# A change to a kernel

A Trainium2 kernel in raw Bass. Each change is traced through the code before it is run; then its result is given, and at the end why.

## The inputs

From the reference program:

~~~python
D_MODEL = 1024
BATCH = 1
SEQ = 128
DEPTH = 1
DEC_BATCH = 1
DEC_SEQ = 512
PAST_LEN = 128
GRID_W = 64
EPS = 1e-6
FOURIER_GROUPS = 8
FOURIER_GROUP_DIM = 128
FOURIER_DIM = FOURIER_GROUPS * FOURIER_GROUP_DIM
D_INNER = 2 * D_MODEL
HEAD_DIM = 64
N_HEADS = D_INNER // HEAD_DIM
N_GROUPS = 4
HEADS_PER_GROUP = N_HEADS // N_GROUPS
D_STATE = 128
GN = N_GROUPS * D_STATE
CONV_DIM = D_INNER + 2 * GN
CONV_W = 5
CHUNK = 128
COL_Z = FOURIER_DIM
COL_XBC = COL_Z + D_INNER
COL_DT = COL_XBC + CONV_DIM
COL_GATE = COL_DT + 2 * N_HEADS
D_IN_PROJ = COL_GATE + 2 * D_MODEL
PEER_HEADS = 8
N_KEYS = 128
N_EXPERTS = N_KEYS * N_KEYS
D_KEY = 256
HALF_KEY = D_KEY // 2
TOPK = 16
TOKEN_BLOCK = 128
kernel_name = 'hybrid_fnet_ssd_peer_diffusion_step'
_drawn_inputs = setup_inputs
def setup_inputs(seed: int = 0) -> dict:
    key = jax.random.key(seed)
    ks = jax.random.split(key, 32)
    f32 = jnp.float32
    nrm = lambda k, shape, s: jax.random.normal(k, shape, f32) * s
    dt0 = jnp.exp(jax.random.uniform(ks[14], (DEPTH, 2, N_HEADS), f32, np.log(1e-3), np.log(1e-1)))
    return {
        'x_prompt': nrm(ks[0], (BATCH, SEQ, D_MODEL), 1.0),
        'x_sample': nrm(ks[1], (DEC_BATCH, DEC_SEQ, D_MODEL), 1.0),
        'state_ssd': nrm(ks[2], (DEC_BATCH, DEPTH, 2, N_HEADS, HEAD_DIM, D_STATE), 0.1),
        'c': nrm(ks[3], (DEC_BATCH, D_MODEL), 1.0),
        'c_ctx': nrm(ks[4], (D_MODEL,), 1.0),
        'w_ada': nrm(ks[5], (DEPTH, D_MODEL, 6 * D_MODEL), 0.3 * D_MODEL ** -0.5),
        'b_ada': nrm(ks[6], (DEPTH, 6 * D_MODEL), 0.02),
        'norm_mix_pre': 1.0 + nrm(ks[7], (DEPTH, D_MODEL), 0.02),
        'norm_mix_post': 1.0 + nrm(ks[8], (DEPTH, D_MODEL), 0.02),
        'norm_ffn_pre': 1.0 + nrm(ks[9], (DEPTH, D_MODEL), 0.02),
        'norm_ffn_post': 1.0 + nrm(ks[10], (DEPTH, D_MODEL), 0.02),
        'w_in': nrm(ks[11], (DEPTH, D_MODEL, D_IN_PROJ), D_MODEL ** -0.5),
        'w_conv': nrm(ks[12], (DEPTH, CONV_W, CONV_DIM), CONV_W ** -0.5),
        'b_conv': nrm(ks[13], (DEPTH, CONV_DIM), 0.02),
        'a_log': jnp.log(jax.random.uniform(ks[15], (DEPTH, 2, N_HEADS), f32, 1.0, 16.0)),
        'dt_bias': dt0 + jnp.log(-jnp.expm1(-dt0)),
        'd_skip': 1.0 + nrm(ks[16], (DEPTH, 2, N_HEADS), 0.1),
        'ssd_norm': 1.0 + nrm(ks[17], (DEPTH, D_INNER), 0.02),
        'w_fourier': nrm(ks[18], (DEPTH, FOURIER_DIM, D_MODEL), FOURIER_DIM ** -0.5),
        'w_ssd_out': nrm(ks[19], (DEPTH, D_INNER, D_MODEL), D_INNER ** -0.5),
        'w_out': nrm(ks[20], (DEPTH, D_MODEL, D_MODEL), D_MODEL ** -0.5),
        'peer_query': nrm(ks[21], (DEPTH, D_MODEL, PEER_HEADS * D_KEY), D_MODEL ** -0.5),
        'peer_sub_keys': nrm(ks[22], (DEPTH, PEER_HEADS, 2, N_KEYS, HALF_KEY), HALF_KEY ** -0.5),
        'peer_u': nrm(ks[23], (DEPTH, N_EXPERTS, D_MODEL), D_MODEL ** -0.5),
        'peer_v': nrm(ks[24], (DEPTH, N_EXPERTS, D_MODEL), D_MODEL ** -0.5),
    }
def setup_inputs(seed=0):
    import zlib
    import numpy as np
    out = dict(_drawn_inputs(seed))
    spreads = {}
    factors = {'state_ssd': 3.555,
     'norm_mix_post': 4.766,
     'norm_ffn_post': 8.0,
     'd_skip': 2.868,
     'ssd_norm': 4.597}
    for name, (base, spread) in spreads.items():
        noise = np.random.default_rng([zlib.crc32(name.encode()), seed]).standard_normal(out[name].shape)
        drawn = base * np.exp(spread * noise) if base else spread * noise
        out[name] = __import__('jax').numpy.asarray(drawn.astype(out[name].dtype))
    for name, factor in factors.items():
        out[name] = (out[name] * factor).astype(out[name].dtype)
    return out
~~~

## The kernel

This version passes the check below. Parts that the changes do not touch are left out, as marked.

~~~python
from contextlib import ExitStack, contextmanager
import numpy as np
import concourse.bass as bass
from concourse import mybir
from concourse.bass import ds
F32 = mybir.dt.float32
BF16 = mybir.dt.bfloat16
U32 = mybir.dt.uint32
I32 = mybir.dt.int32
ACT = mybir.ActivationFunctionType
ALU = mybir.AluOpType
AX = mybir.AxisListType
P = 128
D = 1024
KT = D // P
# ... lines 16 to 21 left out
DI = HEADS * HD
# ... lines 23 to 27 left out
D_IN = COL_GATE + 2 * D
PH, TOPK, NKEY = 8, 16, 128
# ... lines 30 to 88 left out
def gates_before():
    at, done, s = {}, 0, 0
    places = [(name, i) for name in WITH if name[:2] != "WO" for i in range(4)]
    for name, i in places + [(name, i) for i in range(4) for name in ("WO0", "WO1")]:
        at[name, i] = []
        while done >= TOPK * (s + 1):
            at[name, i].append(s)
            s += 1
        done += WITH[name][i]
    return at, s, done
GATES, GATES_DONE, STEPS_DONE = gates_before()
PICKS = PH * TOPK
APART, WHOLE = (1, 2), (3, 4)
GATHERED = 3 * PICKS
U_SLOT = [k % 4 for k in range(PICKS + 32)] + [2 + k % 4 for k in range(PICKS + 32, GATHERED)]
V_SLOT = [k % 4 for k in range(GATHERED)]
def turns(slots):
    seen, number, before = {}, [], []
    for k, slot in enumerate(slots):
        before.append(seen.get(slot, (0, None))[1])
        seen[slot] = (seen.get(slot, (0, None))[0] + 1, k)
        number.append(seen[slot][0])
# ... lines 111 to 113 left out
APART_LEAD = 40
ASTEPS = 2 * PICKS + APART_LEAD
CTX_BESIDE = (5, 5, 5, 5, 4, 4, 0, 0)
APART_BESIDE = (0, 0, 0, 0, 0, 4, 8, 8)
APART_TOP_BESIDE = {3: 0, 5: 1, 7: 2}
APART_TOP_AT = {16 * n - 9: n for n in range(3, 2 * PH)}
APART_EARLY = 20
SOFTMAX_AT = 8
# ... lines 122 to 128 stand in the diff
NSLOT = 6
BLOCKS = ([("u", i) for i in FIRST_ORDER]
          + [blk for i in SECOND_ORDER for blk in (("v", i), ("u", HALF + i))]
          + [("v", HALF + i) for i in SECOND_ORDER])
B_SLOT = ([n % NSLOT for n in range(HALF)] + [n % NSLOT for n in range(2 * HALF)] + [n % NSLOT for n in range(HALF)])
B_TURN, B_BEFORE = turns(B_SLOT)
B_NUMBER = {blk: n for n, blk in enumerate(BLOCKS)}
U_ORDER = FIRST_ORDER + [HALF + i for i in SECOND_ORDER]
S_NUMBER = {i: n for n, i in enumerate(U_ORDER)}
def after_step(n):
# ... lines 139 to 146 stand in the diff
        step = after_step(n)
# ... lines 148 to 163 stand in the diff
BESIDE = {2: 3, 5: 4, 8: 5}
THIRDS = (0, 3, 6, KT)
COPY_AT = {u + 1: i for u, i in BESIDE.items()}
CONV_AT = {2: 2, 4: 3, 7: 4}
SILU_AT = {1: 0, 2: 1, 3: 2, 5: 3, 8: 4}
# ... lines 169 to 177 left out
class Chain:
    def __init__(self, eng, sem):
        self.eng, self.sem, self.n, self.marks = eng, sem, 0, 0
    def __call__(self, ins, wait=None):
        ins.then_inc(self.sem, 1)
        self.n, self.marks = self.n + 1, self.marks + 1
        if wait:
            wait(self.eng, self.sem, self.n)
        else:
            self.eng.wait_ge(self.sem, self.n)
    @contextmanager
    def loop(self, count, steps):
        start, before = self.n, self.marks
# ... lines 191 to 195 left out
def layer_kernel(nc, a, outs):
    y_out, st_out = outs
    with ExitStack() as ctx:
        def sb(name, shape, dt=F32):
            return ctx.enter_context(nc.sbuf_tensor(name, shape, dt))
        def sem(name):
            return ctx.enter_context(nc.semaphore(name))
        bank = [ctx.enter_context(nc.psum_tensor(f"bank{i}", [P, 512], F32)) for i in range(8)]
# ... lines 204 to 222 left out
        KB = 256
        arena = sb("arena", [P, 200 * KB])
        def at(kb, n):
            o = int(kb * KB)
            assert o + n <= 200 * KB, (kb, n)
            return arena[:, o:o + n]
# ... lines 229 to 235 left out
        x0 = at(92, NT * D).rearrange("p (t c) -> p t c", t=NT)
        pos0 = at(112, 4 * D).rearrange("p (t c) -> p t c", t=4)
        adar = at(52, 6 * D)
# ... lines 239 to 254 left out
        Us = [at(kb, NT * 512).rearrange("p (t c) -> p t c", t=NT) for kb in (92, 119.5)]
# ... lines 256 to 263 left out
        yTl = [at(kb, 4 * LAT).rearrange("p (k t) -> p k t", k=4) for kb in (158, 54, 64, 74)]
        a_c = at(186, D)
        a_l = at(142, 4 * D).rearrange("p (t c) -> p t c", t=4)
# ... lines 267 to 270 left out
        mix_c, x1_c, h2c = at(127.25, D), at(110, D), at(114, D)
        mix_l = at(68, 4 * D).rearrange("p (t c) -> p t c", t=4)
        x1_l = at(0, 4 * D).rearrange("p (t c) -> p t c", t=4)
        pos1 = at(142, 4 * D).rearrange("p (t c) -> p t c", t=4)
        rows = [[at(kb, D) for kb in two] for two in ((92, 84), (96, 88), (106, 158), (131.25, 162))]
        h2Tc = at(102, KT * P).rearrange("p (k t) -> p k t", k=KT)
        h2a = at(178, 2 * D).rearrange("p (t c) -> p t c", t=2)
        h2Tp = [at(kb, KT * 2 * P).rearrange("p (k t) -> p k t", k=KT) for kb in (52, 150)]
# ... lines 279 to 302 left out
        score_a = [at(kb, 2 * P) for kb in (*range(142, 150), *range(158, 162), 127.25, 128.25, 129.25, 130.25)]
        urow = [at(kb, D) for kb in (92, 96, 190, 194, 110, 114)]
        vrow = [at(kb, D) for kb in (166, 170, 174, 186)]
        pv_c, pv_a = at(135.25, D), [at(16, D), at(178, D)]
        tables_c = [at(125.75 + 0.5 * i, PICKS) for i in range(3)]
        tables_a = [at(kb, 2 * PICKS) for kb in (198, 199, 108)]
# ... lines 309 to 316 stand in the diff
            first = PICKS
            got = tables_c[which][:, n:n + count] if n < first else tables_a[which][:, n - first:n - first + count]
            return got.bitcast(I32) if which == 0 else got
        IDX, DTAB, WTAB = range(3)
        scratch = at(118, 6 * KB)
# ... lines 322 to 335 left out
        iota = shp[:, 6, :]
        S = {}
        def s(name):
            if name not in S:
                S[name] = sem(name)
            return S[name]
        NAMES = ("consts_in x_in pos_in w_free tm_full tm_free tr_full tr_free cond_ready ada_rows ada_done coef_ready "
                 "identb_ready x_ready ssq1 var1 std1 xn_ready wdt_in dt_full nega v_ready softp dA_ready cs_full "
                 "tmc_ready exps_ready tabs_ready ch_full ch_free conv_done silu_done cb_full cb_done h0_in "
                 "xd_ready st_full st_free cst_out eb_ready dAg_ready e_full e_done m_done yo_full y_full csb_ready csT_full csT_ready "
                 "y_free xD_ready d1_full d1_act d1_dve d2_act d2_full d2_free chm_in posm_in gt_used "
# ... lines 347 to 359 stand in the diff
        def wait_alone(eng, semaphore, value):
            eng.wait_ge(semaphore, value)
            if not isinstance(value, int):
                eng.sem_inc(s("waited"), 1)
        @block.sync
        def _(sp):
# ... lines 366 to 414 left out
            def slot_free(n):
# ... lines 416 to 421 left out
                elif name[0] == "Q":
                    sp.wait_ge(s("fq_full"), 8 * int(name[1]) + 8)
                elif who == "l" and name[:2] == "WO":
# ... lines 425 to 427 left out
            def load_tail(who, name):
# ... lines 429 to 431 left out
                src = {"Z": lambda: win[:, :, COL_Z + 512 * j:COL_Z + 512 * j + 512],
                       "FO": lambda: wf[:, :, wide],
                       "GA": lambda: win[:, :, COL_GATE + 512 * j:COL_GATE + 512 * j + 512],
                       "GB": lambda: win[:, :, COL_GATE + D + 512 * j:COL_GATE + D + 512 * j + 512],
# ... lines 436 to 469 left out
            def block_free(n):
                before = B_BEFORE[n]
                if before is None:
# ... lines 473 to 475 left out
                kind, i = BLOCKS[before]
                if kind == "u":
                    sp.wait_ge(s("s_full"), S_NUMBER[i] + 1)
                else:
                    sp.wait_ge(s("av_done"), i + 1)
            def load_block(n):
                kind, i = BLOCKS[n]
# ... lines 483 to 494 stand in the diff
        def _(pe):
            for nm in ("y_full",):
                pe.nop().then_inc(s(nm), 1)
            mm = nc.tensor.matmul
# ... lines 499 to 502 left out
            def ada_rows(n, slot, first=False):
# ... lines 504 to 507 left out
                for k in range(KT):
                    last = mm(bank[slot][0:2, :], cond[:, k, :], w[:, k, :], start=(k == 0), stop=(k == KT - 1))
# ... lines 510 to 520 left out
            def transpose_unit(u, blocks, bk=None):
                if not isinstance(u, int) or u >= 2:
                    pe.wait_ge(s("tr_free"), u - 1)
                b = bank[5 + (u % 2 if bk is None else bk)]
# ... lines 525 to 532 left out
            def xbc_tile(g, i, thirds=(0, 1, 2)):
# ... lines 534 to 542 left out
                for k in ks:
                    mm(bank[2][:, :], w[:, k, c0:c0 + P], hT[:, k, P:TOK], start=(k == 0), stop=(k == KT - 1),
# ... lines 545 to 547 left out
                for k in range(KT):
                    last = mm(bank[3][:, 0:P], w[:, k, c0:c0 + P], hT[:, k, 0:P],
# ... lines 550 to 557 left out
            for t in range(NT):
                for k in range(KT):
                    last = mm(bank[7][:, 64 * t:64 * t + 64], hT[:, k, t * P:(t + 1) * P], wdt[:, k, :],
# ... lines 561 to 565 left out
            for d in range(2):
                mm(b7[:, :, 32 * d:32 * d + 32], tri[d], dA[:, :, 32 * d:32 * d + 32], start=True, stop=True)
            mm(bank[0][:, 0:320], ones, dA.rearrange("p t h -> p (t h)"), start=True, stop=True).then_inc(s("cs_full"), 1)
            pe.wait_ge(s("identb_ready"), 1)
            def fourier_tile(q):
# ... lines 571 to 578 left out
                for k in range(KT):
                    last = mm(bank[2 + q % 2][:, :], hT[:, k, t * P:(t + 1) * P], w[:, k, :],
# ... lines 581 to 585 left out
            def scan_group(g, overlap):
# ... lines 587 to 598 left out
                for c in range(NT):
                    b = bank[4][:, c * P:(c + 1) * P] if c < 4 else bank[7][:, 0:P]
                    last = mm(b, BT[:, c * P:(c + 1) * P], CT[:, c * P:(c + 1) * P], start=True, stop=True)
                last.then_inc(s("cb_full"), 1)
                pe.wait_ge(s("tr_free"), g * XB_UNITS + T_XB + 7)
                for k, (d, c) in enumerate(STATES):
# ... lines 605 to 609 left out
                    mm(bank[k % 2][:, :], Btok[:, c, :], xd[:, k, :], start=True, stop=True).then_inc(s("st_full"), 1)
# ... lines 611 to 748 left out
            for j in range(4):
# ... lines 750 to 754 left out
                for i in range(4):
                    for k in range(KT):
                        last = mm(bank[j % 2][:, i * P:(i + 1) * P], w[:, k, i * P:(i + 1) * P], h2Tc[:, k, :],
# ... lines 758 to 760 left out
            for q4 in range(4):
                pe.wait_ge(s("ch_free"), 6 * NG + q4 + 1)
                for i in range(4):
                    hi = 4 * q4 + i
                    last = mm(bank[(2, 3, 4, 7)[q4]][:, i * P:(i + 1) * P], qTc[:, hi, :], keys[:, hi, :],
# ... lines 766 to 798 left out
            def out_of_tile(t):
                for j in range(2):
# ... lines 801 to 804 left out
                    for k in range(KT):
                        last = mm(bank[q % 5][:, :], rows_of(k), w[:, k, :], start=(k == 0), stop=(k == KT - 1))
# ... lines 807 to 818 left out
            def queries(half, pair):
# ... lines 820 to 826 left out
                for k in range(KT):
                    last = mm(bank[n % 4][:, 0:2 * P], w[:, k, c0:c0 + P], h2Tp[1 - pair][:, k, :],
                              start=(k == 0), stop=(k == KT - 1))
                last.then_inc(s("fq_full"), 1)
            def scores(h):
                for pair in range(2):
# ... lines 833 to 835 left out
                    for t in range(2):
                        for i in range(2):
                            last = mm(bank[4 + (2 * h + pair) % 4][:, (2 * t + i) * P:(2 * t + i + 1) * P],
# ... lines 839 to 856 left out
            def s_block(i):
                n, number = S_NUMBER[i], B_NUMBER["u", i]
                pe.wait_ge(b_in[B_SLOT[number]], 16 * B_TURN[number])
                if n >= 2:
                    pe.wait_ge(s("s_out"), n - 1)
                ut = blocks[B_SLOT[number]].rearrange("p (k j) -> p k j", k=KT)
                for k in range(KT):
                    last = mm(bank[4 + n % 2][:, 0:2 * P], ut[:, k, :], h2Tp[1][:, k, :], start=(k == 0), stop=(k == KT - 1))
                last.then_inc(s("s_full"), 1)
            def turn_tables():
                pe.wait_ge(s("gw_done"), 1)
                for w, table in enumerate((ij_w[0], ij_w[1], d_w)):
                    for t in range(2):
# ... lines 870 to 888 stand in the diff
                        last = mm(bank[2 * t + half][:, :], Aw[:, i % HALF, t * P:t * P + P], v[:, 512 * half:512 * half + 512],
                                  start=(i == 0), stop=(i == NKEY - 1), skip_group_check=True)
                last.then_inc(s("av_done"), 1)
            pe.wait_ge(s("fs_out"), 2 * PH)
            for n, i in enumerate(FIRST_ORDER):
                s_block(i)
                if n == 58:
# ... lines 896 to 909 stand in the diff
        def _(act):
            A = nc.scalar.activation
            ch = Chain(act, s("act"))
            act.wait_ge(s("consts_in"), 16 * len(CONSTS))
            A(cond[:], cond[:], ACT.Silu).then_inc(s("cond_ready"), 1)
            A(hrow[:, 0, :], hrow[:, 0, :], ACT.Exp).then_inc(s("nega"), 1)
            def take_ada(n):
                act.wait_ge(s("w_free"), n + 1)
                A(adar[0:2, 512 * n:512 * n + 512], bank[n % 2][0:2, :], ACT.Copy).then_inc(s("ada_rows"), 1)
# ... lines 919 to 921 left out
            for t in range(NT):
                act.wait_ge(s("x_ready"), t) if t else act.wait_ge(s("x_in"), 16 * NT)
                A(sq[:, t * D:(t + 1) * D], x0[:, t, :], ACT.Square, accum_out=stat[:, t:t + 1]).then_inc(s("ssq1"), 1)
# ... lines 925 to 938 left out
            def into_cin(g, i):
# ... lines 940 to 942 left out
                A(cin[:, i % 2, 2:130], bank[3][:, 0:P], ACT.Copy)
                A(cin[:, i % 2, 134:646], bank[2][:, :], ACT.Copy).then_inc(s("ch_free"), 1)
# ... lines 945 to 957 left out
            def take_fourier(q):
# ... lines 959 to 962 left out
                A(Us[j][:, t, :], bank[2 + q % 2][:, :], ACT.Copy).then_inc(s("tm_free"), 1)
            def scan_exps(g, overlap):
# ... lines 965 to 973 left out
                A(cbT[:, 0:4, :], bank[4][:, :].rearrange("p (t c) -> p t c", t=4), ACT.Copy)
                A(cbT[:, 4, :], bank[7][:, 0:P], ACT.Copy).then_inc(s("cb_done"), 1)
# ... lines 976 to 1010 left out
            def square(n, src, col, dst=None):
                if n >= 3:
                    act.wait_ge(s("sq_done"), n - 2)
                A(dump[n % 2] if dst is None else dst, src, ACT.Square, accum_out=stat[:, col:col + 1]).then_inc(s("sq_done"), 1)
# ... lines 1015 to 1020 left out
            def take_so(who, name):
                for i, t in enumerate(TILES[who]):
# ... lines 1023 to 1025 left out
                    take(Q[who, name] + i, gt[:, n % 4, 0:256], ACT.Copy, 256, scale=stat[:, 30 + t:31 + t])
# ... lines 1027 to 1041 left out
            def gates(item):
                act.wait_ge(s("u_used"), (item + 1) * TOPK)
                if item >= PH:
                    e, g_ = entries(DTAB, item * TOPK, TOPK), entries(WTAB, item * TOPK, TOPK)
                    A(e, e, ACT.Exp, accum_out=esum_a[:, item - PH:item - PH + 1])
                    A(g_, g_, ACT.Gelu_apprx_tanh).then_inc(s("ge_done"), 1)
                    return
                if item:
                    act.wait_ge(s("w_done"), item)
                A(ex, entries(DTAB, item * TOPK, TOPK), ACT.Exp, accum_out=esum)
                A(ge, dots[item % 2], ACT.Gelu_apprx_tanh).then_inc(s("ge_done"), 1)
# ... lines 1053 to 1058 left out
            def take_odd(f):
# ... lines 1060 to 1062 left out
                A(odds[f % 2], bank[f % 2][:, EVEN:LAT], ACT.Copy).then_inc(s("d2_act"), 1)
            for f in range(KT):
# ... lines 1065 to 1067 left out
                A(Pq[:, f % 2, 0:LAT], bank[5 + f % 2][:, :], ACT.Copy).then_inc(s("d1_act"), 1)
# ... lines 1069 to 1092 left out
            for i, t in enumerate(LAT4):
                take(Q["l", "FO0"] + i, a_out(t, slice(0, 512)), ACT.Copy)
            for j in range(4):
                act.wait_ge(s("ch_full"), 6 * NG + j + 1)
                A(qTc[:, 4 * j:4 * j + 4, :], bank[j % 2][:, :].rearrange("p (i t) -> p i t", i=4),
                  ACT.Copy).then_inc(s("ch_free"), 1)
            for u in range(4):
                act.wait_ge(s("sc_full"), u + 1)
                A(score_c[:, 512 * u:512 * u + 512], bank[(2, 3, 4, 7)[u]][:, :], ACT.Copy).then_inc(s("sc_free"), 1)
            for i, t in enumerate(LAT4):
                between("l", "FO1", i)
                take(Q["l", "FO1"] + i, a_out(t, slice(512, 1024)), ACT.Copy)
# ... lines 1105 to 1118 left out
            act.wait_ge(s("topk_done"), PH)
# ... lines 1120 to 1127 left out
            def take_h2(n):
                t = WO_ORDER[n]
                for h in range(2):
                    u = T_HL + 2 * n + h
                    act.wait_ge(s("tr_full"), u + 1)
                    A(h2Tp[t // 2 - (t % 2 == 0)][:, 4 * h:4 * h + 4, (t + 1) % 2 * P:((t + 1) % 2 + 1) * P],
                      bank[5 + u % 2][:, :].rearrange("p (k t) -> p k t", k=4), ACT.Copy).then_inc(s("tr_free"), 1)
# ... lines 1135 to 1148 left out
            def take_queries(half, pairs=(0, 1)):
                for pair in pairs:
# ... lines 1151 to 1154 left out
                    A(qTl[n % 8], bank[n % 4][:, 0:2 * P], ACT.Copy).then_inc(s("fq_out"), 1)
            def take_scores(h):
                act.wait_ge(s("fs_full"), 2 * h + 1)
                A(score_w[:, :, 256 * h:256 * h + 256], bank[4 + (2 * h) % 4][:, :].rearrange("p (t n) -> p t n", t=2),
                  ACT.Copy).then_inc(s("fs_out"), 1)
                act.wait_ge(s("fs_full"), 2 * h + 2)
                for t in range(2):
                    last = A(score_a[PH * t + h], bank[4 + (2 * h + 1) % 4][:, 256 * t:256 * t + 256], ACT.Copy)
                last.then_inc(s("fs_out"), 1)
            def tile_norm(n, src, out):
                ch(A(out, src, ACT.Square, accum_out=pstat[:, n, 0:1]))
                A(pstat[:, n, 1:2], pstat[:, n, 0:1], ACT.Sqrt, bias=eps[:], scale=1.0 / D).then_inc(s("pv_done"), 1)
# ... lines 1167 to 1176 left out
            for half in range(2, 2 * PH):
# ... lines 1178 to 1180 left out
                if half == 8:
                    for item in late:
                        gates(item)
            take_scores(PH - 1)
            def take_s(n, i):
                act.wait_ge(s("s_full"), n + 1)
                if i >= HALF:
                    act.wait_ge(s("av_done"), i - HALF + 1)
                elif i == 32:
                    act.wait_ge(s("topw_done"), 2 * PH)
                elif i == 48:
                    act.wait_ge(s("u_used"), PICKS + 30)
                A(Aw[:, i % HALF, :], bank[4 + n % 2][:, 0:2 * P], ACT.Gelu_apprx_tanh).then_inc(s("s_out"), 1)
            for n, i in enumerate(FIRST_ORDER):
                take_s(n, i)
                if n == 30:
                    act.wait_ge(s("vc_used"), PICKS)
                    tile_norm(0, pv_c, h2c)
# ... lines 1199 to 1201 left out
                for item in APART_GATES.get(("first", n), []):
                    gates(item)
                if n == 54:
                    store(0, 1)
            act.wait_ge(s("tw_full"), 1)
# ... lines 1207 to 1236 stand in the diff
            tile_norm(2, pv_a[1], scratch[:, 0:D])
            store(2, 3)
            act.wait_ge(s("av_done"), NKEY)
            for t in range(2):
                for half in range(2):
                    last = A(scratch[:, 512 * half:512 * half + 512], bank[2 * t + half][:, :], ACT.Square,
# ... lines 1243 to 1246 left out
            for t in range(2):
                act.wait_ge(s("pv_done"), 4 + t)
                A(pstat[:, 3 + t, 3:4], pstat[:, 3 + t, 1:2], ACT.Sqrt, bias=eps[:], scale=1.0 / D).then_inc(s("pv_done"), 1)
# ... lines 1250 to 1252 left out
        def _(pool):
            TT = nc.gpsimd.tensor_tensor
            with pool.Fori(0, NG) as g:
# ... lines 1256 to 1258 left out
                for k, (d, c) in enumerate(STATES):
                    if k < 4:
                        wait_alone(pool, s("tr_free"), g * XB_UNITS + T_XB + TURN.index(c) + 1)
                    TT(xd[:, k, :].rearrange("p (r w) -> p r w", r=HG), x8[c],
                       dtd[:, c, ds(g * HG + 32 * d, HG)].unsqueeze(2).broadcast_to([P, HG, HD]),
                       ALU.mult).then_inc(s("xd_ready"), 1)
                def decay_dt(u):
# ... lines 1266 to 1268 left out
                    TT(eb, eb, dt_[:, c, ds(g * HG + 32 + 4 * hq, 4)].unsqueeze(2).broadcast_to([P, 4, P]),
                       ALU.mult).then_inc(s("eb_ready"), 1)
                def x_skip(c):
                    wait_alone(pool, s("y_free"), g * NT + c + 1)
                    TT(xD.rearrange("p (r w) -> p r w", r=HG), x8[c],
                       dsum[:, ds(g * HG, HG)].unsqueeze(2).broadcast_to([P, HG, HD]),
                       ALU.mult).then_inc(s("xD_ready"), 1)
# ... lines 1276 to 1279 left out
            def u_row(k):
                if U_BEFORE[k] is not None:
# ... lines 1282 to 1285 left out
            def v_row(k):
                if V_BEFORE[k] is not None:
                    pool.wait_ge(s("vc_used"), V_BEFORE[k] + 1)
# ... lines 1289 to 1292 left out
            for j in range(CSTEPS):
                if j < PICKS:
                    if j % TOPK == 0:
                        pool.wait_ge(s("topk_done"), j // TOPK + 1)
# ... lines 1297 to 1301 left out
            asteps = iter(range(ASTEPS))
            def rows_of_apart(n):
                for _ in range(n):
                    j = next(asteps, None)
                    if j is None:
                        return
                    if j < 2 * PICKS:
                        if j % TOPK == 0:
                            pool.wait_ge(s("topk_done"), PH + j // TOPK + 1)
                        if j == 32:
                            pool.wait_ge(s("out_done"), 16)
# ... lines 1313 to 1326 stand in the diff
                dve.nop().then_inc(s(nm), 1)
            V = nc.vector
            TT, TS, STT, CP = V.tensor_tensor, V.tensor_scalar, V.scalar_tensor_tensor, V.tensor_copy
            ch = Chain(dve, s("dve"))
            def rstd(cols, n, std_sem, var_sem, turn=1):
                TS(cols, cols, 1.0 / n, EPS, ALU.mult, ALU.add).then_inc(s(var_sem), 1)
# ... lines 1333 to 1344 left out
            rstd(stat[:, 0:NT], D, "std1", "var1")
            ch(V.reciprocal(stat[:, 0:NT], stat[:, 0:NT]))
            dve.wait_ge(s("x_ready"), NT - 1)
            for t in range(NT):
                TS(x0[:, t, :], x0[:, t, :], stat[:, t:t + 1], None, ALU.mult).then_inc(s("xn_ready"), 1)
            dve.wait_ge(s("ada_done"), 1)
            ch(TT(mod[:], bank[7][:, 0:96].rearrange("p (m c) -> p m c", c=2),
                  adab[:].unsqueeze(2).broadcast_to([P, 48, 2]), ALU.add))
            for i, (m, n) in enumerate(((SC1, 0), (SC2, 2))):
                STT(scl[:, i], mod[:, m * 8:m * 8 + 8, :], 1.0, norms[:, n, :].unsqueeze(2).broadcast_to([P, KT, 2]),
                    ALU.add, ALU.mult)
            for i, (m, n) in enumerate(((GA1, 1), (GA2, 3))):
                last = TT(scl[:, 2 + i], mod[:, m * 8:m * 8 + 8, :], norms[:, n, :].unsqueeze(2).broadcast_to([P, KT, 2]),
                          ALU.mult)
            last.then_inc(s("coef_ready"), 1)
            dve.wait_ge(s("coef_ready"), 1)
            for t in range(NT):
                who = 1 if t else 0
                for h in range(2):
                    u = T_NORM1 + 2 * t + h
                    dve.wait_ge(s("tr_full"), u + 1)
                    for i in range(4):
                        k = 4 * h + i
                        last = TS(hT[:, k, t * P:(t + 1) * P], bank[5 + u % 2][:, i * P:(i + 1) * P],
                                  scl[:, 0, k, who:who + 1], mod[:, SH1 * 8 + k, who:who + 1], ALU.mult, ALU.add)
# ... lines 1370 to 1375 left out
            all5 = lambda r: r.unsqueeze(1).broadcast_to([P, NT, 64])
            ch(TT(v, b7, all5(hrow[:, 1, :]), ALU.add))
            STT(tmp, v, -1.0, v, ALU.mult, ALU.min).then_inc(s("v_ready"), 1)
            TS(dt_, v, 0.0, None, ALU.max)
            ch(TS(hrow[:, 0, :], hrow[:, 0, :], -1.0, None, ALU.mult))
            dve.wait_ge(s("softp"), 1)
            ch(TT(dt_, dt_, tmp, ALU.add))
            TT(dA, dt_, all5(hrow[:, 0, :]), ALU.mult).then_inc(s("dA_ready"), 1)
            dve.wait_ge(s("cs_full"), 1)
            ch(TS(ncs, b7, -1.0, None, ALU.mult))
# ... lines 1386 to 1395 left out
            TT(dtd, dt_, tmp, ALU.mult).then_inc(s("tabs_ready"), 1)
# ... lines 1397 to 1400 left out
            def convolve(g, i):
# ... lines 1402 to 1407 left out
                ch(TS(o, cin[:, i % 2, 0:644], w(0), convb[:, ds(tile, 1)], ALU.mult, ALU.add))
                for k in range(1, TAPS):
                    last = STT(o, cin[:, i % 2, k:k + 644], w(k), o, ALU.mult, ALU.add)
# ... lines 1411 to 1413 left out
            def scan_group(g, overlap):
# ... lines 1415 to 1426 left out
                per_head = lambda table, c, d: table[:, c, ds(g * HG + 32 * d, HG)].unsqueeze(2).broadcast_to([P, HG, HD])
                dve.wait_ge(s("h0_in"), g * 32 + 32)
                dve.wait_ge(s("tr_free"), g * XB_UNITS + T_XB + 7)
                for k, (d, c) in enumerate(STATES):
                    if c:
# ... lines 1432 to 1434 left out
                        ch(TT(r8(there), r8(here), per_head(ecd, c, d), ALU.mult))
# ... lines 1436 to 1456 left out
                for u in range(2 * NT):
# ... lines 1458 to 1465 left out
                    TT(Mm[:, u % 2], ef, cbT[:, c, :].unsqueeze(1).broadcast_to([P, 4, P]),
                       ALU.mult).then_inc(s("m_done"), 1)
# ... lines 1468 to 1481 left out
            def times_z(who, j):
                for i, t in enumerate(TILES[who]):
# ... lines 1484 to 1486 left out
                    TT(yy, yy, gt[:, n % 4, :], ALU.mult).then_inc(s("gt_used"), 1)
                    beside(who, f"Z{j}", i)
            def times_ga(who, j):
                for i, t in enumerate(TILES[who]):
# ... lines 1491 to 1493 left out
                    TT(ao, ao, gt[:, n % 4, :], ALU.mult).then_inc(s("gt_used"), 1)
# ... lines 1495 to 1516 left out
            def rstd(cols, n, turn):
                TS(cols, cols, 1.0 / n, EPS, ALU.mult, ALU.add).then_inc(s("var"), 1)
                dve.wait_ge(s("std"), turn)
                ch(V.reciprocal(cols, cols))
            def rstd_y(first, end, turn):
# ... lines 1522 to 1524 left out
                TS(cols, cols, 1.0 / DI, EPS, ALU.mult, ALU.add).then_inc(s("var"), 1)
# ... lines 1526 to 1546 left out
            def top(item):
# ... lines 1548 to 1578 left out
                else:
                    STT(entries(IDX, item * TOPK, TOPK), pick[:, 0:16], float(NKEY), pick[:, 16:32],
                        ALU.mult, ALU.add).then_inc(s("topk_done"), 1)
            def u_dot(k):
                item, m = divmod(k, TOPK)
# ... lines 1584 to 1586 left out
                V.tensor_tensor_reduce(out=urow[slot], in0=urow[slot], in1=h2c if item < PH else h2a[:, item // PH - 1, :],
                                       scale=1.0, scalar=0.0, op0=ALU.mult, op1=ALU.add, accum_out=to).then_inc(s("u_used"), 1)
            def weights(item):
                dve.wait_ge(s("ge_done"), item + 1)
                if item < PH:
                    ch(V.reciprocal(erec, esum))
                    STT(entries(WTAB, item * TOPK, TOPK), ge, erec, ex, ALU.mult, ALU.mult).then_inc(s("w_done"), 1)
# ... lines 1594 to 1597 left out
            def v_add(k):
# ... lines 1599 to 1601 left out
                if k % PICKS == 0:
                    TS(pv, vrow[slot], w, None, ALU.mult).then_inc(s("vc_used"), 1)
                else:
                    dve.wait_ge(s("vc_used"), k)
                    STT(pv, vrow[slot], w, pv, ALU.mult, ALU.add).then_inc(s("vc_used"), 1)
# ... lines 1607 to 1617 left out
            def context_steps(n):
                for _ in range(n):
                    j = next(steps, None)
                    if j is not None:
# ... lines 1622 to 1709 left out
            asteps = iter(range(ASTEPS))
            def apart_steps(n):
                for _ in range(n):
                    j = next(asteps, None)
                    if j is None:
                        return
                    if j < 2 * PICKS:
                        u_dot(PICKS + j)
                    if j >= APART_LEAD:
                        if j % TOPK == APART_LEAD % TOPK:
                            weights(PH + (j - APART_LEAD) // TOPK)
                        v_add(PICKS + j - APART_LEAD)
                    if j in APART_TOP_AT:
                        if APART_TOP_AT[j] == NORM_TOPS - PH:
                            dve.wait_ge(s("pv_done"), 2)
                        top(PH + APART_TOP_AT[j])
                    if j == RESULT_1_AT:
                        result(1, pv_a[0], row(3, 1), 2, 1)
            def result(t, pv, gain, done, n):
                dve.wait_ge(s("pv_done"), done)
                ch(V.reciprocal(pstat[:, n, 2:3], pstat[:, n, 1:2]))
                ch(STT(pv, pv, pstat[:, n, 2:3], gain, ALU.mult, ALU.mult))
                TT(x1(t), pv, x1(t), ALU.add).then_inc(s("out_ready"), 1)
            def weigh_whole():
                dve.wait_ge(s("ew_done"), 1)
                by_head = d_w.rearrange("p t (h k) -> p (t h) k", h=PH)
# ... lines 1736 to 1770 stand in the diff
                top(4 * PH + h)
                context_steps(CTX_BESIDE[h])
                if h in APART_TOP_BESIDE:
                    top(PH + APART_TOP_BESIDE[h])
                apart_steps(APART_BESIDE[h])
            result(0, pv_c, row(3, 0), 1, 0)
            apart_steps(SOFTMAX_AT)
# ... lines 1778 to 1786 stand in the diff
                dve.wait_ge(s("pv_done"), 3 + t)
                n = t
                ch(V.reciprocal(pstat[:, n, 2:3], pstat[:, n, 3:4]))
                for half in range(2):
                    part = slice(512 * half, 512 * half + 512)
                    ch(STT(pv_a[0][:, part], bank[2 * (t - 3) + half][:, :], pstat[:, n, 2:3], row(3, 1)[:, part],
                           ALU.mult, ALU.mult))
                TT(x1(t), pv_a[0], x1(t), ALU.add).then_inc(s("out_ready"), 1)
def shape_constants():
# ... lines 1796 to 1803 left out
    sel = np.where((i[:, None] < 96) & (i[:, None] % HEADS == np.arange(HEADS)[None, :]), -1.0, 0.0).astype(f)
    shp[:, 4] = np.where(i[:, None] <= i[None, :], 0, NEG)
    shp[:, 5] = np.where(i[:, None] >= i[None, :], 0, NEG)
# ... lines 1807 to 1810 left out
    quarter = D // 4
# ... lines 1812 to 1839 left out
def kernel(**inputs):
# ... lines 1841 to 1844 left out
    args = {k: nc.dram_tensor(f"in_{k}", v.shape, mybir.dt.from_np(v.dtype), kind="ExternalInput").ap()
            for k, v in arrays.items()}
    outs = (nc.dram_tensor("y_out", (TOK, D), F32, kind="ExternalOutput").ap(),
            nc.dram_tensor("state_out", (2, P, DI), F32, kind="ExternalOutput").ap())
# ... lines 1849 to 1851 left out
    return (y[0:P].reshape(1, P, D), y[P:].reshape(1, LAT, D),
            np.ascontiguousarray(st.transpose(0, 2, 1)).reshape(1, 1, 2, HEADS, HD, P))
~~~

## The check

Each version is built for the chip and then run in the instruction-level simulator with its race detector on. The run must end, and the outputs must be finite and agree with the reference within bounds. A version can fail by a data race, a semaphore race, a deadlock, NaN or inf, wrong values, a read of memory that it has not written, or a refusal by the build. The simulator fills memory that was never written with NaN and refuses most reads of bytes that still belong to an earlier tile.

## Change 1, to the kernel above

~~~diff
--- before.py
+++ after.py
@@ -122,7 +122,7 @@
 UNITS = 32
 UNIT = 8
 APART_BUILD = [int(u % 8 in (1, 4, 7)) for u in range(UNITS)]
-APART_BETWEEN = 112
+APART_BETWEEN = 104
 HALF = NKEY // 2
 FIRST_ORDER = list(range(0, 32)) + list(range(56, 64)) + list(range(32, 56))
 SECOND_ORDER = list(range(HALF))
@@ -139,8 +139,7 @@
     return 16 * n + 24
 START_1 = sum(APART_BESIDE) + APART_EARLY
 START_BETWEEN = START_1 + sum(APART_BUILD)
-START_2 = START_BETWEEN + APART_BETWEEN
-START_LAST = START_2 + sum(APART_BUILD)
+START_LAST = START_BETWEEN + APART_BETWEEN
 def gates_of_apart():
     at = {}
     for n in range(2 * PH):
@@ -148,16 +147,24 @@
         if step < START_1:
             where = ("first", 52 + 2 * n)
         elif step < START_BETWEEN:
-            where = ("build", 0, (step - START_1) * UNITS // sum(APART_BUILD))
-        elif step < START_2:
+            where = ("build", (step - START_1) * UNITS // sum(APART_BUILD))
+        elif step < START_LAST:
             where = ("between", (step - START_BETWEEN) * HALF // APART_BETWEEN)
-        elif step < START_LAST:
-            where = ("build", 1, (step - START_2) * UNITS // sum(APART_BUILD))
         else:
             where = ("last",)
         at.setdefault(where, []).append(PH + n)
     return at
 APART_GATES = gates_of_apart()
+GROUPS, IN_GROUP = 8, 2 * P // 8
+CHUNK = 4
+MULT_LAG = 20
+def mults_at():
+    at = {}
+    for n in range(HALF):
+        at.setdefault(START_BETWEEN + (MULT_LAG + n) * APART_BETWEEN // HALF, []).append(n)
+    return at
+MULTS_AT = mults_at()
+PAIRS = ((6, 7), (0, 1), (2, 3))
 NORM_STEP = max(PICKS + APART_LEAD, START_LAST)
 NORM_TOPS = PH + min(n for j, n in APART_TOP_AT.items() if j > NORM_STEP)
 RESULT_1_AT = NORM_STEP + 8
@@ -309,8 +316,11 @@
         ij_w = [at(kb, 2 * PICKS).rearrange("p (t n) -> p t n", t=2) for kb in (109, 139.25)]
         d_w = at(140.25, 2 * PICKS).rearrange("p (t n) -> p t n", t=2)
         turned_w = at(131.25, 3 * 2 * P).rearrange("p (w t) -> p w t", w=3)
-        hot_i = [at(134.25 + 2 * i, UNIT * HALF).rearrange("p (t i) -> p t i", t=UNIT) for i in range(2)]
+        hot_i = [at(kb, UNIT * P).rearrange("p (t i) -> p t i", t=UNIT) for kb in (134.25, 118)]
         hot_j = [at(36 + 4 * i, UNIT * P).rearrange("p (t j) -> p t j", t=UNIT) for i in range(2)]
+        staged = [at(20 + 8 * i, HALF * IN_GROUP).rearrange("p (i t) -> p i t", i=HALF) for i in range(2)]
+        gates_in = [at(131.25 + 4 * i, GROUPS * CHUNK * IN_GROUP).rearrange("p (g i t) -> p g i t", g=GROUPS, i=CHUNK)
+                    for i in range(2)]
         blocks = [at(20 + 4 * i, D) for i in range(NSLOT)]
         Aw = at(44, HALF * 2 * P).rearrange("p (i t) -> p i t", i=HALF)
         def entries(which, n, count=1):
@@ -347,13 +357,15 @@
                  "sq_done var std rstdy row_full row_free x1c_in x1_in pos1_in x1_done h2_ready "
                  "keys_in keys_l_in fq_full fq_out fs_full fs_out sc_full sc_free topk_done topw_done ge_done w_done u_used "
                  "vc_used pv_done out_ready out_done ew_done gw_done tw_full tw_out ieq_done ihot_done jhot_done "
-                 "g_full g_done s_full s_out av_done dve act waited")
+                 "g_full g_done gs_staged gs_out gm_done s_full s_out av_done dve act waited")
         for nm in NAMES.split():
             s(nm)
         w_in = [sem("w_slot0_in"), sem("w_slot1_in")]
         u_in = [sem(f"u_slot{i}_in") for i in range(6)]
         v_in = [sem(f"v_slot{i}_in") for i in range(4)]
+        gates_sem = [sem(f"gates_slot{i}_in") for i in range(2)]
         b_in = [sem(f"block_slot{i}_in") for i in range(NSLOT)]
+        gates_far = nc.dram_tensor("gates_far", (GROUPS, P, HALF * IN_GROUP), F32).ap()
         block = ctx.enter_context(nc.Block())
         win = a["w_in"].rearrange("(k p) n -> p k n", p=P)
         CONSTS = ["shp", "sel", "cond", "ada_b", "norms", "ssd_norm", "conv_w", "conv_b", "a_log", "dt_bias", "d_skip"]
@@ -483,12 +495,32 @@
                 block_free(n)
                 if HALF <= n < HALF + NSLOT and B_SLOT[n] >= 4:
                     sp.wait_ge(s("g_full"), UNITS)
-                if 3 * HALF <= n < 3 * HALF + NSLOT and B_SLOT[n] >= 4:
-                    sp.wait_ge(s("g_full"), 2 * UNITS)
                 src = a["peer_ut"][i] if kind == "u" else a["peer_v"][NKEY * i:NKEY * i + NKEY, :]
                 sp.dma_start(blocks[B_SLOT[n]], src).then_inc(b_in[B_SLOT[n]], 16)
-            for n in range(len(BLOCKS)):
+            far = gates_far.rearrange("g p (i t) -> p g i t", i=HALF)
+            def load_gates(c):
+                if c >= 2:
+                    sp.wait_ge(s("gm_done"), CHUNK * (c - 1))
+                sp.dma_start(gates_in[c % 2], far[:, :, CHUNK * c:CHUNK * c + CHUNK, :]).then_inc(gates_sem[c % 2], 16)
+            for n in range(HALF):
                 load_block(n)
+            for q in range(GROUPS):
+                sp.wait_ge(s("gs_staged"), 4 * q + 4)
+                sp.dma_start(gates_far[q], staged[q % 2].rearrange("p i t -> p (i t)")).then_inc(s("gs_out"), 16)
+            sp.wait_ge(s("gs_out"), 16 * GROUPS)
+            chunks = iter(range(HALF // CHUNK))
+            for n in range(HALF, len(BLOCKS)):
+                load_block(n)
+                passed = (n - HALF) // 2 if n < 3 * HALF else HALF + (n - 3 * HALF) // 2
+                if n == HALF + NSLOT:
+                    load_gates(next(chunks))
+                    load_gates(next(chunks))
+                if n % 2 and passed >= MULT_LAG + 7 and (passed - MULT_LAG - 7) % CHUNK == 0:
+                    c = next(chunks, None)
+                    if c is not None:
+                        load_gates(c)
+            for c in chunks:
+                load_gates(c)
             sp.wait_ge(s("out_done"), 16 * NT)
             sp.wait_ge(s("cst_out"), NG * 32 + 16)
         @block.tensor
@@ -870,19 +902,21 @@
                         last = nc.tensor.transpose(bank[6 + w // 2][:, (2 * w + t) % 4 * P:((2 * w + t) % 4 + 1) * P],
                                                    table[:, t, :], ident)
                 last.then_inc(s("tw_full"), 1)
-            def build_unit(g, u):
-                n = UNITS * g + u
-                pe.wait_ge(s("ihot_done"), n + 1)
-                pe.wait_ge(s("jhot_done"), n + 1)
-                if n >= 2:
-                    pe.wait_ge(s("g_done"), n - 1)
+            def build_unit(u):
+                pe.wait_ge(s("ihot_done"), u + 1)
+                pe.wait_ge(s("jhot_done"), u + 1)
+                if u >= 3:
+                    pe.wait_ge(s("g_done"), 2 * (u - 2))
+                    pe.wait_ge(s("gs_staged"), u - 2)
                 for t in range(UNIT):
-                    last = mm(bank[6 + u % 2][:, HALF * t:HALF * t + HALF], hot_j[u % 2][:, t, :], hot_i[u % 2][:, t, :],
-                              start=True, stop=True)
+                    last = mm(bank[PAIRS[u % 3][t // 4]][:, P * (t % 4):P * (t % 4) + P], hot_j[u % 2][:, t, :],
+                              hot_i[u % 2][:, t, :], start=True, stop=True)
                 last.then_inc(s("g_full"), 1)
             def v_block(i):
                 number = B_NUMBER["v", i]
                 pe.wait_ge(b_in[B_SLOT[number]], 16 * B_TURN[number])
+                if i >= HALF:
+                    pe.wait_ge(s("gm_done"), i - HALF + 1)
                 v = blocks[B_SLOT[number]]
                 for t in range(2):
                     for half in range(2):
@@ -896,14 +930,12 @@
                     turn_tables()
             pe.wait_ge(s("tw_out"), 1)
             for u in range(UNITS):
-                build_unit(0, u)
-            pe.wait_ge(s("g_done"), UNITS)
+                build_unit(u)
+            pe.wait_ge(s("g_done"), 2 * UNITS)
+            pe.wait_ge(s("gs_staged"), UNITS)
             for i in SECOND_ORDER:
                 v_block(i)
                 s_block(HALF + i)
-            for u in range(UNITS):
-                build_unit(1, u)
-            pe.wait_ge(s("g_done"), 2 * UNITS)
             for i in SECOND_ORDER:
                 v_block(HALF + i)
         @block.scalar
@@ -1207,30 +1239,30 @@
             A(turned_w[:, 0:2, :], bank[6][:, :].rearrange("p (w t) -> p w t", w=2), ACT.Copy)
             A(turned_w[:, 2, :], bank[7][:, 0:2 * P], ACT.Copy).then_inc(s("tw_out"), 1)
             act.wait_ge(s("tw_out"), 1)
-            def weigh_i(g, u):
-                act.wait_ge(s("ieq_done"), UNITS * g + u + 1)
-                for t in range(UNIT):
-                    one = hot_i[u % 2][:, t, :]
-                    last = A(one, one, ACT.Copy, scale=turned_w[:, 2, UNIT * u + t:UNIT * u + t + 1])
-                last.then_inc(s("ihot_done"), 1)
+            def take_gates(u):
+                if u >= 8 and u % 4 == 0:
+                    act.wait_ge(s("gs_out"), 16 * (u // 4 - 1))
+                for q in range(2):
+                    act.wait_ge(s("g_done"), 2 * u + q + 1)
+                    t0 = (UNIT * u + 4 * q) % IN_GROUP
+                    last = A(staged[u // 4 % 2][:, :, t0:t0 + 4],
+                             bank[PAIRS[u % 3][q]][:, :].rearrange("p (t i) -> p i t", t=4)[:, HALF:, :], ACT.Copy)
+                last.then_inc(s("gs_staged"), 1)
             for u in range(UNITS):
-                weigh_i(0, u)
-                for item in APART_GATES.get(("build", 0, u), []):
+                take_gates(u)
+                for item in APART_GATES.get(("build", u), []):
                     gates(item)
             for n, i in enumerate(SECOND_ORDER):
                 take_s(HALF + n, HALF + i)
                 for item in APART_GATES.get(("between", n), []):
                     gates(item)
-            for u in range(UNITS):
-                weigh_i(1, u)
-                for item in APART_GATES.get(("build", 1, u), []):
-                    gates(item)
-            act.wait_ge(s("vc_used"), 2 * PICKS)
-            act.wait_ge(s("topk_done"), NORM_TOPS)
-            tile_norm(1, pv_a[0], scratch[:, 0:D])
             for n, item in enumerate(APART_GATES.get(("last",), [])):
                 gates(item)
-                if n == 1:
+                if n == 0:
+                    act.wait_ge(s("vc_used"), 2 * PICKS)
+                    act.wait_ge(s("topk_done"), NORM_TOPS)
+                    tile_norm(1, pv_a[0], scratch[:, 0:D])
+                if n == 2:
                     store(1, 2)
             act.wait_ge(s("vc_used"), 3 * PICKS)
             act.wait_ge(s("topk_done"), 3 * PH)
@@ -1313,14 +1345,28 @@
                         u_row(PICKS + j)
                     if j >= APART_LEAD:
                         v_row(PICKS + j - APART_LEAD)
-            def build(g):
-                for u in range(UNITS):
-                    rows_of_apart(APART_BUILD[u])
             rows_of_apart(START_1)
-            build(0)
-            rows_of_apart(APART_BETWEEN)
-            build(1)
-            rows_of_apart(ASTEPS)
+            pool.wait_ge(s("tw_out"), 1)
+            def weigh_i(u):
+                pool.wait_ge(s("ieq_done"), u + 1)
+                TT(hot_i[u % 2], hot_i[u % 2],
+                   turned_w[:, 2, UNIT * u:UNIT * u + UNIT].unsqueeze(2).broadcast_to([P, UNIT, P]),
+                   ALU.mult).then_inc(s("ihot_done"), 1)
+            def gate_block(n):
+                pool.wait_ge(s("s_out"), HALF + n + 1)
+                pool.wait_ge(gates_sem[n // CHUNK % 2], 16 * (n // CHUNK // 2 + 1))
+                part = Aw[:, n, :].rearrange("p (g t) -> p g t", g=GROUPS)
+                TT(part, part, gates_in[n // CHUNK % 2][:, :, n % CHUNK, :], ALU.mult).then_inc(s("gm_done"), 1)
+            weigh_i(0)
+            weigh_i(1)
+            for u in range(UNITS):
+                rows_of_apart(APART_BUILD[u])
+                if u + 2 < UNITS:
+                    weigh_i(u + 2)
+            for j in range(START_BETWEEN, ASTEPS):
+                rows_of_apart(1)
+                for n in MULTS_AT.get(j, []):
+                    gate_block(n)
         @block.vector
         def _(dve):
             for nm in ("y_free",):
@@ -1736,35 +1782,31 @@
                 ch(V.tensor_reduce(sums_w, by_head, AX.X, ALU.add))
                 ch(V.reciprocal(sums_w, sums_w))
                 TT(by_head, by_head, sums_w.unsqueeze(2).broadcast_to([P, 2 * PH, TOPK]), ALU.mult).then_inc(s("gw_done"), 1)
-            def equal_i(g, u):
-                n = UNITS * g + u
-                if n >= 2:
-                    dve.wait_ge(s("g_full"), n - 1)
-                TT(hot_i[u % 2], iota[:, HALF * g:HALF * g + HALF].unsqueeze(1).broadcast_to([P, UNIT, HALF]),
-                   turned_w[:, 0, UNIT * u:UNIT * u + UNIT].unsqueeze(2).broadcast_to([P, UNIT, HALF]),
-                   ALU.is_equal).then_inc(s("ieq_done"), 1)
-                if u < 2:
-                    dve.wait_ge(s("s_full"), HALF * (g + 1))
-                    if g:
-                        dve.wait_ge(s("av_done"), HALF * g)
-                TT(hot_j[u % 2], iota.unsqueeze(1).broadcast_to([P, UNIT, P]),
-                   turned_w[:, 1, UNIT * u:UNIT * u + UNIT].unsqueeze(2).broadcast_to([P, UNIT, P]),
-                   ALU.is_equal).then_inc(s("jhot_done"), 1)
-            def gate_unit(g, u):
-                n = UNITS * g + u
-                dve.wait_ge(s("g_full"), n + 1)
+            def equal(u):
+                if u >= 2:
+                    dve.wait_ge(s("g_full"), u - 1)
+                for w, hot, done in ((0, hot_i, "ieq_done"), (1, hot_j, "jhot_done")):
+                    if w and u < 2:
+                        dve.wait_ge(s("s_full"), HALF)
+                    TT(hot[u % 2], iota.unsqueeze(1).broadcast_to([P, UNIT, P]),
+                       turned_w[:, w, UNIT * u:UNIT * u + UNIT].unsqueeze(2).broadcast_to([P, UNIT, P]),
+                       ALU.is_equal).then_inc(s(done), 1)
+            def gate_unit(u):
+                dve.wait_ge(s("g_full"), u + 1)
                 if u == 0:
-                    dve.wait_ge(s("s_out"), HALF + HALF * g)
-                part = Aw[:, :, UNIT * u:UNIT * u + UNIT]
-                TT(part, part, bank[6 + u % 2][:, :].rearrange("p (t i) -> p i t", t=UNIT), ALU.mult).then_inc(s("g_done"), 1)
-            def build(g):
-                equal_i(g, 0)
-                equal_i(g, 1)
+                    dve.wait_ge(s("s_out"), HALF)
+                for q in range(2):
+                    part = Aw[:, :, UNIT * u + 4 * q:UNIT * u + 4 * q + 4]
+                    TT(part, part, bank[PAIRS[u % 3][q]][:, :].rearrange("p (t i) -> p i t", t=4)[:, 0:HALF, :],
+                       ALU.mult).then_inc(s("g_done"), 1)
+            def build():
+                equal(0)
+                equal(1)
                 for u in range(UNITS):
                     apart_steps(APART_BUILD[u])
-                    gate_unit(g, u)
+                    gate_unit(u)
                     if u + 2 < UNITS:
-                        equal_i(g, u + 2)
+                        equal(u + 2)
             context_steps(4)
             for h in range(PH):
                 top(3 * PH + h)
@@ -1778,9 +1820,7 @@
             weigh_whole()
             apart_steps(APART_EARLY - SOFTMAX_AT)
             dve.wait_ge(s("tw_out"), 1)
-            build(0)
-            apart_steps(APART_BETWEEN)
-            build(1)
+            build()
             apart_steps(ASTEPS)
             result(2, pv_a[1], row(3, 1), 3, 2)
             for t in WHOLE:
~~~

### Trace

1. The diff, hunk by hunk:
 - Constants: `APART_BETWEEN` 112 to 104; `START_2` removed; gate places renamed; new `GROUPS=8`, `IN_GROUP=32`, `CHUNK=4`, `MULT_LAG=20`, `MULTS_AT`, `PAIRS`.
 - Arena: `hot_i` at 134.25 and 118 (4 KiB each), `staged` at 20 and 28 (8 KiB each), `gates_in` at 131.25 and 135.25 (4 KiB each).
 - Semaphores `gs_staged`, `gs_out`, `gm_done`, two `gates_sem`; DRAM `gates_far`.
 - Sync: stores of `staged`, loads of `gates_in`, the block loop split in two.
 - PE: one build of 32 units into bank pairs (6,7), (0,1), (2,3); `v_block` waits `gm_done`.
 - ACT: `take_gates` replaces `weigh_i`; the norm of tile 1 moves into the last gates.
 - Pool: takes `weigh_i`, adds `gate_block`.
 - DVE: `equal` and a two-part `gate_unit`; one build.

2. Step numbers. `START_1` = 20+20 = 40, `START_BETWEEN` = 40+12 = 52, `START_LAST` = 156, `NORM_STEP` = max(168,156) = 168. `MULTS_AT` runs from 52+32 = 84 to 52+(83*104)//64 = 186, below `ASTEPS` = 296, so all 64 multiplications are issued.

3. Does `hot_i[1]` at 118..122 collide with `scratch` at 118..124? `APART_TOP_AT` has steps 39, 55, 71 and so on. The build runs steps 40..51, so no top falls inside it. The top at 55 comes after `gate_unit(31)`, which waits `g_full` 32, when PE has finished reading. What else uses `scratch` in left-out lines is not visible.

4. `hot_i[0]` covers 134.25..138.25 and `pv_c` begins at 135.25; `result(0, pv_c, ...)` is earlier on DVE, and its `ch` waits close the `pv_c` writes. `turned_w` is 131.25..134.25, clear of `hot_i`. `gates_in` ends at 139.25, where `ij_w[1]` begins.

5. Are `turned_w` and `hot_i` still live when `gates_in` is loaded? Sync first passes `sp.wait_ge(s("gs_out"), 16 * GROUPS)`. That needs all eight stores, thus `gs_staged` 32, thus all `g_done`, thus `g_full` 32, thus every `ihot_done` and `jhot_done`. All readers are finished.

6. `staged` covers block slots 0..3. ACT's first write waits `g_done` 1, which follows `s_out` HALF on DVE, so PE has finished the first 64 `s_block` reads. Reloads of slots 0..3 come after the full `gs_out` total. Slots 4 and 5 hold `hot_j`, and their reload waits `g_full` 32.

7. PE banks. Unit 0 uses 6 and 7 after `tw_out`; unit 3 reuses them after `g_done` 2 and `gs_staged` 1, which are unit 0's; unit 31 waits 58 and 29, unit 28's. DVE reads a bank first, and ACT reads it only after `g_done` 2u+q+1, so the two engines never meet in a bank. The Trainium skill's PSUM page makes even two overlapping reads a collision, and that wait keeps them apart. Eight outputs of 128 columns fill two banks exactly.

8. Hot slots. DVE's `equal(2)` waits `g_full` 1, PE's end of unit 0. Pool's `weigh_i(2)` waits `ieq_done` 3, and PE waits `ihot_done` 3. Pool's operands are all SBUF: `hot_i`, `turned_w` (after `tw_out`), `Aw`, `gates_in`. None is in PSUM.

9. Loads of `gates_in`. Chunk 2 waits `gm_done` 4, which is the end of chunk 0, before it reuses slot 0. Pool waits 16 for chunk 0 and 32 for chunk 2 on `gates_sem[0]`; chunk 2's DMA cannot start before chunk 0 was waited for. One transfer at a time is in flight per semaphore.

10. Deadlock? Chunk c loads at passed = 19+4c and waits `gm_done` 4(c-1). Block 4c-5 is multiplied near pair 15+4c, four pairs earlier. Chunk 15 comes at passed = 79, within the 96 pairs of the tail. ACT's last items start with PH+9, needing step 159; then `vc_used` 256 needs step 167, before DVE's wait for `pv_done` 2 at step 176 (result 1) or 183. `store(1, 2)` follows item PH+11, which needs step 191, after result 1. No cycle appears.

11. `v_block(64)` waits `gm_done` 1; `gate_block(0)` waits `s_out` 65, and `take_s` has by then written `Aw[:,0,:]` after `av_done` 1. Ordered.

12. Now the stores of `staged`. Sync runs
 `sp.wait_ge(s("gs_staged"), 4 * q + 4)` and then `sp.dma_start(gates_far[q], ...).then_inc(s("gs_out"), 16)`.
 For q = 0 it waits 4 and issues; for q = 1 it waits 8 and issues. Nothing between the two waits for the first store to finish. Both increment the one semaphore `gs_out`.

13. The reader is ACT: `if u >= 8 and u % 4 == 0: act.wait_ge(s("gs_out"), 16 * (u // 4 - 1))`. At u = 8 it waits for 16, to be sure that store 0 has left `staged[0]`. ACT has already raised `gs_staged` to 8 at u = 7, so store 1 may already be in flight. Could store 1 wait on something that follows ACT's wait? It waits only `gs_staged` 8, which precedes the wait. So 32 increments are possible while the wait asks for 16.

14. Is order on the sync queue enough? The Trainium skill's DMA page says completion is not FIFO per issuing engine, and that two DMAs in flight on one semaphore can fill each other's count: store 0's partial increments and store 1's partial increments may sum to 16. Each transfer has 128 partitions, so it spreads over 16 engines, each posting its own increment. The wait at 16 therefore names no particular store.

15. A middle trip and the last: at u = 12 the wait is 32, while stores 0, 1 and 2 may be out (`gs_staged` 12 is reached at u = 11). At u = 28 the wait is 96, with store 6 (needing 28) possibly out beside store 5. Every one of the six waits at u = 8..28 has this shape. If it passes early, `take_gates` overwrites `staged[0]` while store 0 still reads it. The other new DMA semaphores, `gates_sem` and `b_in`, are kept one per slot; `gs_out` alone is shared by both `staged` slots.

16. Does a neighbouring line serialise the stores after all? PE's `gs_staged` wait, DVE's `g_full` and Sync's block loads all sit on other semaphores; the total `16 * GROUPS` on Sync comes only after all eight. None orders store 1 after store 0. The suspicion stands.

17. Weighing. The buffers, banks and step numbers check out in the printed lines, and no cycle was found. The one fault is the shared `gs_out`: a wait for 16 that increments of store 0 or store 1 can meet, open on every schedule in which store 1 is issued unordered with store 0's completion. The overwrite of `staged` would be its consequence and needs unlucky timing. The forecast is a semaphore race at ACT's wait in `take_gates(8)`, with some chance that the two stores are taken as ordered and the version passes.

Verdict before the run: it fails with a semaphore race (chance of passing: 22 in 100).

### Result

The version failed with a semaphore race.

~~~text
SemaphoreRace: SP (I-430) increments semaphore 198:gs_out from 16 to 32 and is not ordered after Activation (I-8061)'s wait for it >= 16, which can be met by SP (I-428) (incremented it to 16) and also by this update: on hardware the wait may pass after either.
~~~

## Trying a fix

Steps 12 to 15 found this fault: SP's I-428 and I-430 are stores 0 and 1, raising `gs_out` to 16 and 32, and Activation's I-8061 is the wait at u = 8. Holding each store until the earlier total arrives mends all six waits with one guard.

~~~diff
--- before.py
+++ after.py
@@ -507,4 +507,6 @@
             for q in range(GROUPS):
                 sp.wait_ge(s("gs_staged"), 4 * q + 4)
+                if q:
+                    sp.wait_ge(s("gs_out"), 16 * q)
                 sp.dma_start(gates_far[q], staged[q % 2].rearrange("p i t -> p (i t)")).then_inc(s("gs_out"), 16)
             sp.wait_ge(s("gs_out"), 16 * GROUPS)
~~~

Store q is issued only after `gs_out` reaches 16 * q, so its increments follow all those that ACT's wait for 16 * q counts. The guard waits only for stores already issued, so it adds no cycle, semaphore or buffer. The remaining risk is a second fault behind the first, most likely in arena space shared with left-out lines or in the later `gates_in` loads; the printed orderings there hold up, so passing is more likely. Chance of passing: 77 in 100.

The patched version passed the check.

The run confirms that holding store q until `gs_out` reaches `16 * q` ends the race; the patched version was not run on a chip. It cures the fault but adds more order than needed: stores 0 and 1 read different halves of `staged` and could overlap, and now no two stores do. One semaphore per half, in the store, Sync's total and ACT's wait, would keep that overlap.

## Why change 1 failed

The deciding rule comes from the Trainium skill's DMA page: one semaphore per in-flight slot, because transfers in flight together can fill each other's count. An increment outside the count is safe if ordered after the wait or after the increments it counted. Before the change no store of `staged` existed: the gates went from PSUM into `Aw`.

A chip could be harmed (not run): ACT could overwrite `staged[0]` while store 0 still reads it.

The trace in hindsight. Steps 12 to 15 decided it and hold, apart from one side remark in step 15.

That remark speaks of "The other new DMA semaphores, `gates_sem` and `b_in`", but `b_in` already stood in the kernel before the change; `gates_sem` is new.

The arithmetic of steps 2, 9 and 10 recounts as stated. Step 3 leaves other users of `scratch` open because lines are left out. The message and the patched version settle step 16's question whether another line orders the stores: none did. The trace named no second fault, and the passing run showed none.

To carry over. When DMAs share a completion semaphore, check that every increment a wait does not count is ordered after that wait, or after the increments that it counts. A semaphore per slot or a wait between the transfers are two ways to get this; with a semaphore per slot, the slot's next transfer must still be ordered in one of these two ways.
